# A change to a kernel

A Trainium2 kernel in raw Bass. Each change is traced through the code before it is run; then its result is given, and at the end why.

## The inputs

From the reference program:

~~~python
D_MODEL = 1024
BATCH = 1
SEQ = 512
DEPTH = 2
GRID_W = 64
CTX_LEN = 256
N_MIXERS = 4
EPS = 1e-6
ROPE_THETA = 10000.0
NEG_INF = -1e30
Q_BLOCK = 128
HEAD_DIM = 64
D_FF = -(-(8 * D_MODEL) // (3 * 256)) * 256
SWA_HEADS = D_MODEL // HEAD_DIM
SWA_KV_HEADS = 4
SWA_WINDOW = 128
NA_HEADS = D_MODEL // HEAD_DIM
NA_KH = 8
NA_KW = 16
NA_QCB = 16
NA_SLAB = 2 * NA_KW
POOL_WINDOWS = (2, 4, 8, 16)
POOL_GROUPS = len(POOL_WINDOWS)
POOL_DG = D_MODEL // POOL_GROUPS
MLA_HEADS = 16
MLA_NOPE = 64
MLA_ROPE = 32
MLA_V = 64
MLA_Q_RANK = 256
MLA_KV_RANK = 128
DEPTH_2 = 1
NSA_HEADS = 8
NSA_KV_GROUPS = 2
NSA_HPG = NSA_HEADS // NSA_KV_GROUPS
CMP_STRIDE = 16
CMP_BLOCK = 2 * CMP_STRIDE
CMP_HIDDEN = 256
SEL_BLOCK = 64
SEL_TOPK = 16
SEL_LOCAL = 2
WINDOW = 512
NSA_QBLOCK = 64
DN_HEADS = 8
DN_CONV = 4
DN_CHUNK = 64
REL_BUCKETS = 32
REL_MAX_DIST = 1024
N_EXPERTS = 16
N_GROUPS = 4
EXPERTS_PER_GROUP = N_EXPERTS // N_GROUPS
TOPK_GROUPS = 1
TOPK = 2
D_EXPERT = 512
MOE_BLOCK = 256
def setup_inputs(seed=0):
    out = dict(first_inputs(seed))
    for name, value in second_inputs(seed + 1).items():
        if name != "x":
            out[name + "_2"] = value
    return out
def setup_inputs(seed=0):
    import zlib
    import numpy as np
    out = dict(_drawn_inputs(seed))
    spreads = {}
    factors = {'b_ada': 4.002,
     'g_mix': 8.0,
     'swa_g_q': 8.0,
     'swa_g_k': 8.0,
     'swa_sink': 8.0,
     'na_g_q': 8.0,
     'na_g_k': 8.0,
     'na_rpb': 8.0,
     'rel_bias_2': 8.0,
     'router_b_2': 3.879,
     'ada_b_2': 3.364,
     'norm1_g_2': 8.0,
     'norm2_g_2': 18.497,
     'qk_norm_g_2': 8.0,
     'cmp_pos_2': 8.0,
     'cmp_w1_2': 5.227,
     'cmp_w2_2': 4.178,
     'dn_a_log_2': 4.887,
     'dn_dt_bias_2': 5.21,
     'dn_norm_g_2': 47.952,
     'w_branch_a_2': 3.055}
    for name, (base, spread) in spreads.items():
        noise = np.random.default_rng([zlib.crc32(name.encode()), seed]).standard_normal(out[name].shape)
        drawn = base * np.exp(spread * noise) if base else spread * noise
        out[name] = jnp.asarray(drawn.astype(out[name].dtype))
    for name, factor in factors.items():
        out[name] = (out[name] * factor).astype(out[name].dtype)
    return out
~~~

## The kernel

This version passes the check below. Parts that the changes do not touch are left out, as marked.

~~~python
from contextlib import ExitStack, contextmanager
import numpy as np
import concourse.bass as bass
from concourse import mybir
ALU = mybir.AluOpType
# ... lines 6 to 11 stand in the diff
LAT = 512
CTX = 256
TOK = LAT + CTX
D_FF = 2816
KF = D_FF // P
DH = 64
SCALE = DH ** -0.5
EPS = 1e-6
NEG = -1e30
GRID_W = 64
SWA_KV = 4
BAND = 3 * P
RING = 4
SLAB = KF * P
# ... lines 26 to 31 stand in the diff
IN_Q, IN_KV, IN_GATE, IN_DN, IN_BETA, IN_Z, IN_MERGE = 0, 512, 1280, 1304, 2840, 2856, 3368
def bucket(dist):
    exact = 16
    far = np.maximum(dist, exact).astype(np.float32)
    large = exact + (np.log(far / np.float32(exact)) / np.float32(np.log(1024 / exact)) * np.float32(32 - exact)).astype(np.int32)
    return np.where(dist < exact, np.maximum(dist, 0), np.minimum(large, 31))
def tables():
# ... lines 39 to 58 left out
    for kind, cb in enumerate((0, 1, 3)):
# ... lines 60 to 67 left out
    lev = np.zeros((P, 6, P))
    for n in range(6):
        s = 1 << n
        lev[:, n] = same & (a[:, None] // (2 * s) == a[None, :] // (2 * s)) & (a[:, None] // s % 2 == 1) & (a[None, :] // s % 2 == 0)
    out["lev"] = lev.reshape(P, -1)
    half = np.arange(CHUNK)
    out["tri"] = a[:, None] <= half[None, :]
    out["low"] = a[:, None] > half[None, :]
    out["eye2"] = a[:, None] == half[None, :]
    out["last2"] = same & (a[:, None] == CHUNK - 1)
# ... lines 78 to 83 stand in the diff
        o[32] = dist < 0
        return o
    out["hot_rev"] = hot(511 - np.arange(640))
# ... lines 87 to 93 stand in the diff
    for n in names:
        where[n] = (at, t[n].shape[1])
        at += t[n].shape[1]
    return where, at
class Net:
    def __init__(self, nc, ctx, dram, debug=None):
        self.nc, self.dram, self.stages, self.used = nc, dram, 0, []
        sb = lambda name, shape: ctx.enter_context(nc.sbuf_tensor(name, shape, F32))
        self.h = sb("residual", [P, KD, TOK])
        self.a = sb("normed", [P, KD, TOK])
        self.arena = sb("arena", [P, RING * SLAB + KF * TOK])
        self.ring = self.arena[:, 0:RING * SLAB].rearrange("p (s n) -> p s n", s=RING)
        self.big = self.arena[:, RING * SLAB:]
        self.where, n = pack(RESIDENT)
        self.extras, _ = pack(LOADED)
        self.const = sb("const", [P, n])
        self.vt = sb("vectors", [P, 3, P])
        self.mod = sb("mods", [P, 3, 48, 2])
# ... lines 112 to 117 stand in the diff
        return self.const[0:rows, at:at + n]
    def extra(self, name, rows=P):
        at, n = self.extras[name]
        return self.dram["more_tables"][0:rows, at:at + n]
    @contextmanager
    def stage(self, *names):
        self.stages += 1
        sems = [self.nc.alloc_semaphore(f"{n}_{self.stages}") for n in names]
        if self.used:
            self.nc.clear_and_free_semaphores(self.used)
        with self.nc.Block() as block:
            yield (block, *sems)
        self.used = sems
def newton(nc, dve, rstd, mean, temp, step, at):
    nc.vector.tensor_tensor(temp, rstd, rstd, ALU.mult).then_inc(step, 1)
    dve.wait_ge(step, at + 1)
    nc.vector.scalar_tensor_tensor(out=temp, in0=temp, scalar=-0.5, in1=mean, op0=ALU.mult, op1=ALU.mult).then_inc(step, 1)
    dve.wait_ge(step, at + 2)
    nc.vector.scalar_tensor_tensor(out=rstd, in0=temp, scalar=1.5, in1=rstd, op0=ALU.add, op1=ALU.mult).then_inc(step, 1)
    dve.wait_ge(step, at + 3)
V_BADA, V_GMIX, V_GFFN = 0, 96, 112
V_ADA2, V_N1, V_N2, V_C, V_CC, V_C2 = 0, 48, 56, 64, 72, 80
V_CONV, V_GAIN, V_POS = 0, 48, 57
G_SWA_Q, G_SWA_K, G_NA_Q, G_NA_K, G_QK0, G_DN = 0, 1, 2, 3, 4, 8
def load_inputs(net):
    nc, d = net.nc, net.dram
    rows = net.work[:, 0:3 * P].rearrange("p (s n) -> p s n", s=3)
# ... lines 145 to 147 left out
    with net.stage(*names) as (block, tables_in, rows_in, tokens_in, rows_zero, turned, copied, vecs_done, silu_done):
# ... lines 149 to 162 left out
        for half in range(2):
# ... lines 164 to 173 left out
        def _(sp):
            sp.dma_start(net.const[:], d["tables"]).then_inc(tables_in, 16)
            sp.dma_start(xin, d["x"][0].rearrange("(t p) n -> p t n", p=P)).then_inc(tokens_in, 16)
            sp.dma_start(cin, d["ctx"][0].rearrange("(t p) n -> p t n", p=P)).then_inc(tokens_in, 16)
        @block.gpsimd
        def _(pool):
            nc.gpsimd.memset(rows[:], 0.0).then_inc(rows_zero, 1)
        @block.scalar
        def _(act):
            act.wait_ge(rows_zero, 1)
            for dst, src in loads:
                act.dma_start(dst, src).then_inc(rows_in, 16)
            for g in range(1, 16, 2):
                act.wait_ge(turned, 3 + g + 1)
                n = 4 if g < 8 else 2
                dst = net.h[:, g % 8, 0:LAT] if g < 8 else net.h[:, g % 8, LAT:TOK]
                nc.scalar.activation(dst, net.ps[:, g % 8, 0:n * P], ACT.Copy).then_inc(copied, 1)
            act.wait_ge(vecs_done, 3)
            for n, at in enumerate((V_C, V_CC, V_C2, V_C2)):
                l = 2 if n >= 2 else 0
                for ll in ((0, 1) if n < 2 else (2,)):
                    nc.scalar.activation(net.cond[:, ll, :, n % 2], net.vt[:, 1, at:at + KD], ACT.Silu).then_inc(silu_done, 1)
        @block.tensor
        def _(pe):
            pe.wait_ge(tables_in, 16)
            pe.wait_ge(rows_in, 16 * len(loads))
            for s in range(3):
                nc.tensor.transpose(net.ps[:, s, 0:P], rows[:, s, :], net.c("ident")).then_inc(turned, 1)
            pe.wait_ge(tokens_in, 32)
            for g in range(16):
# ... lines 204 to 207 left out
                src, n = (xin, 4) if g < 8 else (cin, 2)
                for t in range(n):
                    mm = nc.tensor.transpose(net.ps[:, g % 8, t * P:(t + 1) * P], src[:, t, (g % 8) * P:(g % 8 + 1) * P], net.c("ident"))
                mm.then_inc(turned, 1)
        @block.vector
        def _(dve):
            for s in range(3):
                dve.wait_ge(turned, s + 1)
                nc.vector.tensor_copy(net.vt[:, s, :], net.ps[:, s, 0:P]).then_inc(vecs_done, 1)
            for g in range(0, 16, 2):
                dve.wait_ge(turned, 3 + g + 1)
                n = 4 if g < 8 else 2
                dst = net.h[:, g % 8, 0:LAT] if g < 8 else net.h[:, g % 8, LAT:TOK]
                nc.vector.tensor_copy(dst, net.ps[:, g % 8, 0:n * P]).then_inc(copied, 1)
# ... lines 222 to 274 left out
def modulate(net, layer, shift, scales, tokens, permute=False):
# ... lines 276 to 279 left out
    with net.stage("squared", "summed", "mean_done", "ln_done", "rstd_done", "newton_step", "scaled") as (
# ... lines 281 to 299 left out
        def _(pe):
            for c in range(KD):
                pe.wait_ge(squared, c + 1)
                for lo, hi in segs:
                    mm = nc.tensor.matmul(sums[:, lo:hi], net.c("ones"), sq[:, c % 2, lo:hi], start=(c == 0), stop=(c == KD - 1))
                mm.then_inc(summed, 1)
        @block.vector
        def _(dve):
# ... lines 308 to 311 left out
            for c in range(KD):
                if permute:
                    dst = net.a[:, c, 0:LAT].rearrange("p (b r c) -> p r b c", r=8, c=16)
# ... lines 315 to 323 left out
    for first, count in columns:
# ... lines 325 to 333 left out
        for at, count, src in loads:
            sp.dma_start(ring_slab(net, n % RING, k, width)[:, :, at:at + count], src).then_inc(loaded[n % RING], 16)
def slab_counts(slabs):
    total, out = [0] * RING, []
# ... lines 338 to 341 left out
def heads_qk(net, jobs):
# ... lines 343 to 354 left out
    turned = net.ps[:, 6, :]
# ... lines 356 to 359 left out
    with net.stage(*names) as (block, *sems):
        slab_in, (slab_used, squared, summed, mean_done, ln_done, rstd_done, newton_step, normed, rotated, sin_done, cos_done, roped) = sems[:RING], sems[RING:]
        @block.sync
        def _(sp):
            load_slabs(net, sp, slabs, KD, P, slab_in, slab_used)
# ... lines 365 to 414 left out
        def _(dve):
# ... lines 416 to 420 left out
            for n in range(N):
                _, _, gain, dst, t, rope = jobs[n]
# ... lines 423 to 451 left out
def token_major(net, jobs, width, func=ACT.Copy):
# ... lines 453 to 456 left out
    with net.stage(*names) as (block, *sems):
# ... lines 458 to 461 left out
        def _(sp):
            load_slabs(net, sp, slabs, KD, width, slab_in, slab_used)
# ... lines 464 to 478 left out
        def _(act):
            for i in range(0, len(tiles), 2):
                n, _, m, dst = tiles[i]
                act.wait_ge(tile_done, i + 1)
                nc.scalar.activation(dst, net.ps[0:m, i % 8, 0:n_cols[n]], func).then_inc(even_out, 1)
        @block.vector
        def _(dve):
            for i in range(1, len(tiles), 2):
                n, _, m, dst = tiles[i]
                dve.wait_ge(tile_done, i + 1)
                nc.vector.tensor_copy(dst, net.ps[0:m, i % 8, 0:n_cols[n]]).then_inc(odd_out, 1)
class Unit:
    def __init__(self, pair, b, qt, keys, biased, blocks, start=None, gate=None, first=True, last=True):
        self.pair, self.b, self.qt, self.keys, self.biased, self.blocks = pair, b, qt, keys, biased, blocks
        self.start, self.gate, self.first, self.last = start, gate, first, last
        self.lo, self.hi = keys[0][0], keys[-1][0] + keys[-1][1]
        self.steps = 2 + (start is not None) + (gate is not None)
def attention(net, groups, q_in, copies, biases, make_units, buf, out):
    nc = net.nc
    at = [0]
    def take(*shape):
        n = int(np.prod(shape))
        ap = buf[:, at[0]:at[0] + n]
        at[0] += n
        return ap if len(shape) == 1 else ap.rearrange("p (s n) -> p s n", s=shape[0])
# ... lines 504 to 510 left out
    ends = [n for n, u in enumerate(units) if u.b == 1 and u.last]
# ... lines 512 to 515 left out
    turn = net.ps[:, 4:6, :].rearrange("p b n -> p (b n)")
# ... lines 517 to 522 left out
        def _(sp):
            if NB:
                with sp.Fori(0, groups) as g:
                    sp.wait_ge(vector_free, g + 1)
                    for dst, src in biases(g):
                        sp.dma_start(dst, src).then_inc(bias_in, 16)
# ... lines 529 to 558 left out
                            mm = nc.tensor.transpose(turn[0:w, j * P:(j + 1) * P], probs[:, n % 2, lo:lo + w], net.c("ident"))
# ... lines 560 to 575 left out
                        nc.tensor.transpose(back, mixed_heads[:, e % 2, :], net.c("ident")).then_inc(heads_turned, 1)
# ... lines 577 to 659 left out
def gate_of(net, layer, which, n, w):
    return net.mod[:, layer, which * KD + n, w:w + 1]
def project_back(net, w, k_chunks, source, layer, which, tokens, permuted=False):
# ... lines 663 to 670 left out
        slab_in, (product, added, gated) = sems[:RING], sems[RING:]
        @block.sync
        def _(sp):
            load_slabs(net, sp, slabs, k_chunks, P, slab_in, product)
# ... lines 675 to 703 left out
    TURNS = KF // 2
    wv = w.rearrange("(k p) n -> p k n", p=P)
    hidden = net.big.rearrange("p (n t) -> p n t", n=KF)
    silu = net.work[:, 0:2 * TOK].rearrange("p (s n) -> p s n", s=2)
# ... lines 708 to 711 left out
        slab_in, (product, silu_done, pair_done) = sems[:RING], sems[RING:]
# ... lines 713 to 733 left out
        def _(act):
            with act.Fori(0, TURNS) as i:
                for p in range(2):
                    act.wait_ge(product, i * RING + (2 * p + 1))
                    act.wait_ge(pair_done, i * 2 + (p + 1))
                    nc.scalar.activation(silu[:, p, 0:tokens], out(2 * p), ACT.Silu).then_inc(silu_done, 1)
# ... lines 740 to 752 left out
    hidden = net.big.rearrange("p (n t) -> p n t", n=KF)
# ... lines 754 to 772 left out
        def _(sp):
            sp.dma_start(mask, net.extra("swa_mask")).then_inc(mask_in, 16)
            sp.dma_start(sinks, d["swa_sink"].partition_broadcast(P)).then_inc(mask_in, 16)
            sp.wait_ge(mask_in, 32)
        @block.vector
        def _(dve):
            nc.vector.memset(zero, 0.0).then_inc(zeroed, 1)
            dve.wait_ge(zeroed, 1)
# ... lines 781 to 810 left out
    rows = net.big[:, 0:4 * D].rearrange("p (t n) -> p t n", t=4)
    with net.stage("turned", "even_out", "odd_out", "stored") as (block, turned, even_out, odd_out, stored):
        @block.tensor
        def _(pe):
            for i in range(8):
                for c in range(4):
                    mm = nc.tensor.transpose(net.ps[:, i, c * P:(c + 1) * P], net.h[:, 4 * (i % 2) + c, (i // 2) * P:(i // 2 + 1) * P], net.c("ident"))
                mm.then_inc(turned, 1)
        @block.scalar
        def _(act):
            for i in range(0, 8, 2):
                act.wait_ge(turned, i + 1)
                nc.scalar.activation(rows[:, i // 2, 0:BANK], net.ps[:, i, :], ACT.Copy).then_inc(even_out, 1)
        @block.vector
        def _(dve):
            for i in range(1, 8, 2):
                dve.wait_ge(turned, i + 1)
                nc.vector.tensor_copy(rows[:, i // 2, BANK:2 * BANK], net.ps[:, i, :]).then_inc(odd_out, 1)
        @block.sync
        def _(sp):
            for t in range(4):
                sp.wait_ge(even_out, t + 1)
                sp.wait_ge(odd_out, t + 1)
                sp.dma_start(out[0, t * P:(t + 1) * P, :], rows[:, t, :]).then_inc(stored, 16)
            sp.wait_ge(stored, 64)
def program(nc, dram, out, upto=9):
    with ExitStack() as ctx:
        net = Net(nc, ctx, dram)
# ... lines 839 to 847 left out
def prepare_biases(net):
    nc, d = net.nc, net.dram
    na_table = nc.dram_tensor("na_table", (16, 15 * 64), F32, kind="Internal").ap()
    rel_table = nc.dram_tensor("rel_table", (8, 640), F32, kind="Internal").ap()
    net.na_bias = nc.dram_tensor("na_bias", (16, 16, 15 * 48), F32, kind="Internal").ap()
    net.rel_bias = nc.dram_tensor("rel_bias_tiles", (8, P, LAT), F32, kind="Internal").ap()
    raw = net.work[0:16, 0:15 * 31].rearrange("p (r c) -> p r c", c=31)
    wide = net.work[0:16, 512:512 + 15 * 64].rearrange("p (r c) -> p r c", c=64)
# ... lines 856 to 889 left out
        def _(pe):
            pe.wait_ge(scaled, 2)
            for b, (lo, hi) in enumerate(((0, 512), (512, 640))):
                nc.tensor.matmul(net.ps[0:8, b, 0:hi - lo], rel_far, hot[:, lo:hi], start=True, stop=True).then_inc(rel_done, 1)
# ... lines 894 to 900 left out
    modulate(net, 1, 0, (4, 5), TOK, permute=True)
# ... lines 902 to 916 left out
        def _(sp):
            sp.dma_start(mask.rearrange("p k n -> p (k n)"), net.extra("na_mask")).then_inc(mask_in, 16)
            sp.wait_ge(mask_in, 16)
        @block.vector
        def _(dve):
            nc.vector.memset(zero, 0.0).then_inc(zeroed, 1)
            dve.wait_ge(zeroed, 1)
# ... lines 924 to 956 left out
        big = net.big
# ... lines 958 to 985 left out
    rows = net.work[0:32, 512:640]
    carry = net.work[0:32, 640:648].rearrange("p (q b) -> p q b", q=2)
    wide = lambda ap: ap.unsqueeze(1).to_broadcast([P, 8, 4])
# ... lines 989 to 993 left out
        def _(sp):
            sp.dma_start(slab[:, :, 0:24], w[:, :, IN_GATE:IN_GATE + 24]).then_inc(weights_in, 16)
            sp.dma_start(slab[:, :, 24:40], w[:, :, IN_BETA:IN_BETA + 16]).then_inc(weights_in, 16)
            for dst, src in ((alog, d["dn_a_log_2"]), (dtb, d["dn_dt_bias_2"])):
                sp.dma_start(dst, src[0].partition_broadcast(P)).then_inc(consts_in, 16)
# ... lines 999 to 1014 left out
            nc.tensor.transpose(net.ps[0:32, 3, 0:P], sp_.g.rearrange("p c h -> p (c h)"), net.c("ident")).then_inc(g_turned, 1)
            pe.wait_ge(rows_summed, 1)
            nc.tensor.transpose(net.ps[:, 4, 0:32], rows, net.c("ident")[0:32, 0:32]).then_inc(sums_turned, 1)
# ... lines 1018 to 1042 left out
            def linked(ins):
                nonlocal links
                links += 1
                ins.then_inc(link, 1)
                dve.wait_ge(link, links)
# ... lines 1048 to 1086 left out
def compress(net, sp_):
# ... lines 1088 to 1098 left out
    with net.stage(*names) as (block, slab_in, w1_in, w2_in, hot_in, strip_done, strip_out, windows_done, hidden_done, gelu_done,
# ... lines 1100 to 1166 left out
        def _(dve):
# ... lines 1168 to 1175 left out
            for i in range(2):
# ... lines 1177 to 1179 left out
                src = bass.AP(strip.tensor, strip.offset, [list(part), [1, 32], [LAT, 2], [16, N_CMP]])
# ... lines 1181 to 1195 left out
def sparse_attention(net, sp_):
# ... lines 1197 to 1208 left out
    def take(n):
        at[0] += n
        return buf[:, at[0] - n:at[0]]
# ... lines 1212 to 1224 left out
    def units(g):
        out = []
        for pair in range(2):
            for qt in range(4):
                for b in range(2):
                    h, half = 2 * pair + b, slice(b * DH, (b + 1) * DH)
# ... lines 1231 to 1242 left out
def short_convolution(net, sp_):
# ... lines 1244 to 1250 left out
    with net.stage(*names) as (block, *sems):
        slab_in, (product, padded_zero, copied, convolved, silu_done, tap) = sems[:RING], sems[RING:]
        @block.sync
        def _(sp):
            load_slabs(net, sp, slabs, KD, P, slab_in, product)
# ... lines 1256 to 1278 left out
        def _(dve):
            nc.vector.memset(padded, 0.0).then_inc(padded_zero, 1)
            for n in range(N):
# ... lines 1282 to 1284 left out
                weight = lambda j: net.vt[:, 2, V_CONV + j * 12 + n:V_CONV + j * 12 + n + 1]
                to = sums[:, n % 2, :]
# ... lines 1287 to 1291 left out
    with net.stage("squared", "summed", "sum_out", "ln_done", "rstd_done", "newton_step", "normed") as (
# ... lines 1293 to 1295 left out
        total, temp = net.work[:, 5 * LAT:6 * LAT], net.work[:, 6 * LAT:7 * LAT]
# ... lines 1297 to 1311 left out
        def _(pe):
            for n in range(8):
                pe.wait_ge(squared, n + 1)
                if n >= 2:
                    pe.wait_ge(sum_out, n - 1)
                nc.tensor.matmul(net.ps[:, n % 2, :], net.c("blk64"), sq[:, n % 2, :], start=True, stop=True).then_inc(summed, 1)
# ... lines 1318 to 1326 left out
def delta_net(net, sp_):
# ... lines 1328 to 1330 left out
    def take(*shape):
        n = int(np.prod(shape))
        at[0] += n
        ap = buf[:, at[0] - n:at[0]]
        return ap.rearrange("p (h n) -> p h n", h=shape[0]) if len(shape) == 2 else ap
    LEVELS = 6
# ... lines 1337 to 1339 left out
    lev = take(LEVELS, P)
# ... lines 1341 to 1347 left out
    bank = lambda n, w=P: net.ps[:, n, 0:4 * w].rearrange("p (h n) -> p h n", h=4)
# ... lines 1349 to 1357 left out
    with net.stage(*names) as (block, tables_in, zeroed, fixed, chunk_free, diag_ready, running, dist_ready, decayed, grams,
# ... lines 1359 to 1362 left out
        def _(sp):
            sp.dma_start(lev.rearrange("p h n -> p (h n)"), net.extra("lev")).then_inc(tables_in, 16)
# ... lines 1365 to 1392 left out
                    mm = nc.tensor.transpose(bank(2)[:, h], k_bd[:, h, :], net.c("ident"))
# ... lines 1394 to 1436 left out
        def _(dve):
# ... lines 1438 to 1440 left out
            with dve.Fori(0, 8) as c:
                links = 0
                def linked(ins):
                    nonlocal links
                    links += 1
                    ins.then_inc(link, 1)
                    dve.wait_ge(link, c * NL + links)
# ... lines 1448 to 1451 left out
                v.tensor_copy(inv, pairs(net.c("ident"), P))
                v.tensor_copy(inv_t, pairs(net.c("ident"), P)).then_inc(inverse_ready, 1)
# ... lines 1454 to 1463 left out
                for n in range(LEVELS):
# ... lines 1465 to 1479 left out
                    if n < LEVELS - 1:
                        dve.wait_ge(w2_done, c * LEVELS + (n + 1))
                        v.tensor_tensor(mask_x, low_bd, pairs(lev[:, n + 1, :], P), ALU.mult).then_inc(masked, 1)
# ... lines 1483 to 1490 left out
                v.tensor_copy(v_new, bank(3, CHUNK)).then_inc(v_new_ready, 1)
# ... lines 1492 to 1499 left out
                v.tensor_scalar(rowsum, rowsum, 1.0 / DH, EPS, ALU.mult, ALU.add).then_inc(sums_ready, 1)
# ... lines 1501 to 1508 left out
                if links < NL:
                    dve.sem_inc(link, NL - links)
                dve.sem_inc(chunk_free, 1)
def merge_branches(net, sp_):
# ... lines 1513 to 1516 left out
    silu = net.work[:, 0:2 * LAT].rearrange("p (s n) -> p s n", s=2)
    names = [f"slab_in{s}" for s in range(RING)] + ["product", "silu_done", "gated"]
    with net.stage(*names) as (block, *sems):
        slab_in, (product, silu_done, gated) = sems[:RING], sems[RING:]
        @block.sync
        def _(sp):
            load_slabs(net, sp, slabs, KD, P, slab_in, product)
        @block.tensor
        def _(pe):
            for n in range(4):
                pe.wait_ge(slab_in[n], counts[n])
                for k in range(KD):
                    mm = nc.tensor.matmul(net.ps[:, n, :], ring_slab(net, n, KD, P)[:, k, :], net.a[:, k, 0:LAT], start=(k == 0), stop=(k == KD - 1))
                mm.then_inc(product, 1)
        @block.scalar
        def _(act):
            for n in range(4):
                act.wait_ge(product, n + 1)
                if n >= 2:
                    act.wait_ge(gated, n - 1)
                nc.scalar.activation(silu[:, n % 2, :], net.ps[:, n, :], ACT.Silu).then_inc(silu_done, 1)
        @block.vector
        def _(dve):
            for n in range(4):
                dve.wait_ge(silu_done, n + 1)
                nc.vector.scalar_tensor_tensor(out=sp_.yb[:, n, :], in0=sp_.yb[:, n, :], scalar=net.vt[:, 2, V_GAIN + G_DN:V_GAIN + G_DN + 1],
                                               in1=silu[:, n % 2, :], op0=ALU.mult, op1=ALU.mult).then_inc(gated, 1)
# ... lines 1544 to 1548 left out
    with net.stage(*names) as (block, *sems):
        slab_in, (product, sigmoid_done, weighted, merged) = sems[:RING], sems[RING:]
        @block.sync
        def _(sp):
            for n in range(KD):
                for s in range(RING):
                    if n:
                        sp.wait_ge(product, 4 * (n - 1) + s + 1)
                    if s < 2:
                        first = IN_MERGE + s * D + n * P
                        sp.dma_start(ring_slab(net, s, KD, P), wv[:, :, first:first + P]).then_inc(slab_in[s], 16)
# ... lines 1560 to 1562 left out
        def _(pe):
            for n in range(KD):
                for s in range(RING):
# ... lines 1566 to 1568 left out
                    depth, src = (KD, net.a) if s < 2 else (4, (sp_.ya, sp_.yb)[s - 2])
# ... lines 1570 to 1574 left out
        def _(act):
            for n in range(KD):
                for s in range(2):
                    act.wait_ge(product, 4 * n + s + 1)
                    if n >= 2:
                        act.wait_ge(merged, n - 1)
                    nc.scalar.activation(gate[:, 2 * (n % 2) + s, :], net.ps[:, 4 * (n % 2) + s, :], ACT.Sigmoid).then_inc(sigmoid_done, 1)
        @block.vector
        def _(dve):
            for n in range(KD):
                for s in range(2):
                    dve.wait_ge(product, 4 * n + s + 3)
                    dve.wait_ge(sigmoid_done, 2 * n + s + 1)
                    if n:
                        dve.wait_ge(merged, n)
# ... lines 1590 to 1622 stand in the diff
            for t in range(4):
                for k in range(KD):
# ... lines 1625 to 1638 stand in the diff
            links = 0
            def linked(ins):
                nonlocal links
                links += 1
                ins.then_inc(link, 1)
                dve.wait_ge(link, links)
            def first_best(values, n, to):
# ... lines 1646 to 1651 left out
            dve.wait_ge(scored, 1)
# ... lines 1653 to 1658 left out
            linked(v.tensor_reduce(group, sums, AX.X, ALU.max))
            first_best(group, 4, group_one)
            spread = masked.rearrange("p t (g e) -> p t g e", g=4)
            chosen = group_one.unsqueeze(3).to_broadcast([P, 4, 4, 4])
            linked(v.tensor_tensor(spread, member, chosen, ALU.mult))
            linked(v.tensor_scalar(group_one, group_one, -1.0, 1e30, ALU.add, ALU.mult))
            linked(v.tensor_tensor(spread, spread, chosen, ALU.add))
# ... lines 1666 to 1757 stand in the diff
    sparse_attention(net, sp_)
    short_convolution(net, sp_)
    delta_net(net, sp_)
    merge_branches(net, sp_)
# ... lines 1762 to 1769 stand in the diff
          "cmp_w2_2", "dn_conv_w_2", "dn_a_log_2", "dn_dt_bias_2", "dn_norm_g_2", "w_branch_a_2", "w_branch_b_2", "w_out_2",
          "moe_w_gate_2", "moe_w_up_2", "moe_w_down_2"]
def kernel(**inputs):
    import concourse.bacc as bacc
    from concourse.bass_utils import run_bass_kernel_spmd
    nc = bacc.Bacc("TRN2", target_bir_lowering=False, num_devices=1)
# ... lines 1776 to 1784 left out
~~~

## The check

Each version is built for the chip and then run in the instruction-level simulator with its race detector on. The run must end, and the outputs must be finite and agree with the reference within bounds. A version can fail by a data race, a semaphore race, a deadlock, NaN or inf, wrong values, a read of memory that it has not written, or a refusal by the build. The simulator fills memory that was never written with NaN and refuses most reads of bytes that still belong to an earlier tile. The race detector takes semaphore waits and drains, with what follows from them, as order. Queue order serves between TensorE's matmuls and transposes, except in the row-tile case below; on another engine it does not order a compute instruction's write after an earlier compute instruction's read, whatever the distance. It also counts as data races, when nothing orders them, two engines on one PSUM bank and 32-partition quadrant, reads included; two matmuls from different row tiles of one tiling mode into one bank and quadrant; and two Pool instructions in which different Q7 cores both read or both write the same 16 partitions, the cores being counted from each operand's start partition. A wait on an engine's compute instruction covers its earlier compute instructions. Most reads of SBUF or PSUM bytes last written under another tensor's name are refused, padding included.

## Change 1, to the kernel above

~~~diff
--- before.py
+++ after.py
@@ -6,6 +6,7 @@
 ACT = mybir.ActivationFunctionType
 AX = mybir.AxisListType
 F32 = mybir.dt.float32
+I32 = mybir.dt.int32
 P = 128
 D = 1024
 KD = D // P
@@ -26,6 +27,7 @@
 BANK = 512
 N_EXP = 16
 D_EXP = 512
+BLOCKS = 2 * LAT // P + N_EXP
 CHUNK = 64
 N_CMP = LAT // 16 - 1
 GDN_H = 8
@@ -78,6 +80,9 @@
     out["cmp_ok"] = (np.arange(4)[None, :] * P + i[:, None] >= 31)
     out["eps"] = np.full((P, 1), EPS)
     out["iota16"] = np.arange(16) + np.zeros((P, 1))
+    out["upper"] = i[:, None] < i[None, :]
+    out["blocks"] = np.arange(BLOCKS) + np.zeros((P, 1))
+    out["tokens"] = np.arange(4)[None, :] * P + i[:, None]
     def hot(dist):
         o = np.zeros((P, dist.size))
         o[:32] = (bucket(dist)[None, :] == np.arange(32)[:, None]) & (dist >= 0)[None, :]
@@ -87,7 +92,7 @@
     out["hot_fwd"] = hot(np.arange(992) - 511)
     return {k: np.ascontiguousarray(v, np.float32) for k, v in out.items()}
 RESIDENT = ["ident", "ones", "blk64", "rot", "cos", "sin", "tri", "low", "eye2", "last2", "cmp_ok", "iota16", "eps"]
-LOADED = ["lev", "swa_mask", "na_mask", "hot_rev", "hot_fwd"]
+LOADED = ["upper", "blocks", "tokens", "lev", "swa_mask", "na_mask", "hot_rev", "hot_fwd"]
 def pack(names):
     t = tables()
     at, where = 0, {}
@@ -112,6 +117,12 @@
         self.vec = sb("scales", [P, 9, KD])
         self.cond = sb("cond", [P, 3, KD, 2])
         self.work = sb("work", [P, 3840])
+        self.share = sb("shares", [P, 4, 2])
+        self.slot_tokens = sb("slot_tokens", [P, BLOCKS + 2])
+        integers = lambda name, shape: ctx.enter_context(nc.sbuf_tensor(name, shape, I32))
+        self.slots = integers("slots", [P, 8])
+        self.block_expert = integers("block_expert", [P, BLOCKS])
+        self.rows_wanted = integers("rows_wanted", [P, 2])
         self.ps = ctx.enter_context(nc.psum_tensor("ps", [P, 8, BANK], F32))
     def c(self, name, rows=P):
         at, n = self.where[name]
@@ -1590,33 +1601,60 @@
                     nc.vector.tensor_tensor(parts[:, s, :], gate[:, 2 * (n % 2) + s, :], net.ps[:, 4 * (n % 2) + 2 + s, :], ALU.mult).then_inc(weighted, 1)
                 dve.wait_ge(weighted, 2 * n + 2)
                 nc.vector.tensor_tensor(sp_.merged[:, n, :], parts[:, 0, :], parts[:, 1, :], ALU.add).then_inc(merged, 1)
-def route(net, sp_):
+def route(net):
     nc, d = net.nc, net.dram
-    net.expert_weights = nc.dram_tensor("expert_weights", (N_EXP, LAT), F32, kind="Internal").ap()
+    net.token_rows = nc.dram_tensor("token_rows", (LAT, D), F32, kind="Internal").ap()
+    slot_table = nc.dram_tensor("slot_table", ((BLOCKS + 2) * P, 1), F32, kind="Internal").ap()
     at = [0]
     def take(*shape):
         n = int(np.prod(shape))
         at[0] += n
         ap = net.work[:, at[0] - n:at[0]]
-        return ap.rearrange("p (t n) -> p t n", t=4) if n > 4 else ap
+        return ap.rearrange("p (t n) -> p t n", t=4) if len(shape) == 2 else ap
     rw = net.ring[:, 0, 0:KD * N_EXP].rearrange("p (k n) -> p k n", k=KD)
     rb = net.ring[:, 1, 0:N_EXP]
-    score, sel, duo, group, best, hit, index, masked, one, two, weight = (
+    tabs = net.ring[:, 2, 0:P + BLOCKS + 4]
+    upper, block_no, token_no = tabs[:, 0:P], tabs[:, P:P + BLOCKS], tabs[:, P + BLOCKS:]
+    table = net.ring[0:BLOCKS + 2, 3, 0:P]
+    score, sel, duo, group, best, hit, index, masked, one, two, both = (
         take(4, N_EXP), take(4, N_EXP), take(4, 24), take(4, 4), take(4), take(4, N_EXP), take(4, N_EXP), take(4, N_EXP),
         take(4, N_EXP), take(4, N_EXP), take(4, N_EXP))
     group_one = take(4, 4)
-    rows = net.work[0:N_EXP, 1024:1024 + LAT]
+    ends, ends_b, used = take(N_EXP), take(N_EXP), take(N_EXP)
+    place, slot = take(4, N_EXP), take(4, 2)
+    reached, expert = take(BLOCKS * N_EXP), take(BLOCKS)
+    rows = net.big[:, 0:4 * D].rearrange("p (t n) -> p t n", t=4)
     iota = lambda n: net.c("iota16")[:, 0:n].unsqueeze(1).to_broadcast([P, 4, n])
     wide = lambda ap, n: ap.unsqueeze(2).to_broadcast([P, 4, n])
-    with net.stage("weights_in", "logits", "scored", "link", "turned", "rows_done", "stored") as (
-            block, weights_in, logits, scored, link, turned, rows_done, stored):
+    names = ("weights_in", "tables_in", "logits", "scored", "link", "both_ready", "counted", "rows_turned", "rows_copied",
+             "rows_stored", "table_zero", "table_clear", "slots_ready", "scattered", "table_in", "table_turned")
+    with net.stage(*names) as (block, weights_in, tables_in, logits, scored, link, both_ready, counted, rows_turned, rows_copied,
+                               rows_stored, table_zero, table_clear, slots_ready, scattered, table_in, table_turned):
         @block.sync
         def _(sp):
             sp.dma_start(rw, d["router_w_2"].rearrange("(k p) n -> p k n", p=P)).then_inc(weights_in, 16)
             sp.dma_start(rb, d["router_b_2"].partition_broadcast(P)).then_inc(weights_in, 16)
-            sp.wait_ge(rows_done, 1)
-            sp.dma_start(net.expert_weights, rows).then_inc(stored, 16)
-            sp.wait_ge(stored, 16)
+            first = net.extras["upper"][0]
+            sp.dma_start(tabs, d["more_tables"][:, first:first + P + BLOCKS + 4]).then_inc(tables_in, 16)
+            sp.wait_ge(table_zero, 1)
+            by_block = slot_table.rearrange("(j p) o -> j (p o)", p=P)
+            sp.dma_start(by_block, table).then_inc(table_clear, 16)
+            for t in range(4):
+                sp.wait_ge(rows_copied, 2 * t + 2)
+                sp.dma_start(net.token_rows[t * P:(t + 1) * P], rows[:, t, :]).then_inc(rows_stored, 16)
+            sp.wait_ge(scattered, 8 * 16)
+            sp.dma_start(table, by_block).then_inc(table_in, 16)
+            sp.wait_ge(rows_stored, 4 * 16)
+        @block.gpsimd
+        def _(pool):
+            nc.gpsimd.memset(table, 0.0).then_inc(table_zero, 1)
+            pool.wait_ge(tables_in, 16)
+            pool.wait_ge(table_clear, 16)
+            pool.wait_ge(slots_ready, 1)
+            for t in range(4):
+                for w in range(2):
+                    nc.gpsimd.indirect_dma_start(slot_table, bass.IndirectOffsetOnAxis(net.slots[:, 2 * t + w:2 * t + w + 1], 0),
+                                                 token_no[:, t:t + 1], None).then_inc(scattered, 16)
         @block.tensor
         def _(pe):
             pe.wait_ge(weights_in, 32)
@@ -1625,14 +1663,31 @@
                     mm = nc.tensor.matmul(net.ps[:, 0, t * N_EXP:(t + 1) * N_EXP], net.a[:, k, t * P:(t + 1) * P], rw[:, k, :],
                                           start=(k == 0), stop=(k == KD - 1))
             mm.then_inc(logits, 1)
-            pe.wait_ge(link, LINKS)
+            for n in range(8):
+                if n >= 4:
+                    pe.wait_ge(rows_copied, n - 3)
+                for k in range(4):
+                    mm = nc.tensor.transpose(net.ps[:, 4 + n % 4, k * P:(k + 1) * P],
+                                             net.a[:, n % 2 * 4 + k, n // 2 * P:(n // 2 + 1) * P], net.c("ident"))
+                mm.then_inc(rows_turned, 1)
+            pe.wait_ge(tables_in, 16)
+            pe.wait_ge(both_ready, 1)
             for t in range(4):
-                mm = nc.tensor.transpose(net.ps[0:N_EXP, 1, t * P:(t + 1) * P], weight[:, t, :], net.c("ident"))
-            mm.then_inc(turned, 1)
+                for s in range(t + 1):
+                    nc.tensor.matmul(net.ps[:, 1, t * N_EXP:(t + 1) * N_EXP], upper if s == t else net.c("ones"), both[:, s, :],
+                                     start=(s == 0), stop=(s == t))
+            for s in range(4):
+                mm = nc.tensor.matmul(net.ps[:, 2, 0:N_EXP], net.c("ones"), both[:, s, :], start=(s == 0), stop=(s == 3))
+            mm.then_inc(counted, 1)
+            pe.wait_ge(table_in, 16)
+            nc.tensor.transpose(net.ps[:, 3, 0:BLOCKS + 2], table, net.c("ident")[0:BLOCKS + 2, 0:BLOCKS + 2]).then_inc(table_turned, 1)
         @block.scalar
         def _(act):
             act.wait_ge(logits, 1)
             nc.scalar.activation(score, net.ps[:, 0, 0:4 * N_EXP].rearrange("p (t n) -> p t n", t=4), ACT.Sigmoid).then_inc(scored, 1)
+            for n in range(8):
+                act.wait_ge(rows_turned, n + 1)
+                nc.scalar.activation(rows[:, n // 2, n % 2 * BANK:(n % 2 + 1) * BANK], net.ps[:, 4 + n % 4, :], ACT.Copy).then_inc(rows_copied, 1)
         @block.vector
         def _(dve):
             v = nc.vector
@@ -1666,92 +1721,182 @@
             first_best(masked, N_EXP, one)
             linked(v.scalar_tensor_tensor(out=masked, in0=one, scalar=-2e30, in1=masked, op0=ALU.mult, op1=ALU.add))
             first_best(masked, N_EXP, two)
-            linked(v.tensor_tensor(one, one, two, ALU.add))
-            linked(v.tensor_tensor(weight, one, score, ALU.mult))
-            linked(v.tensor_reduce(best, weight, AX.X, ALU.add))
+            v.tensor_tensor(both, one, two, ALU.add).then_inc(both_ready, 1)
+            linked(v.tensor_tensor(masked, one, score, ALU.mult))
+            linked(v.tensor_reduce(net.share[:, :, 0], masked, AX.X, ALU.add))
+            linked(v.tensor_tensor(masked, two, score, ALU.mult))
+            linked(v.tensor_reduce(net.share[:, :, 1], masked, AX.X, ALU.add))
+            linked(v.tensor_tensor(best, net.share[:, :, 0], net.share[:, :, 1], ALU.add))
             linked(v.reciprocal(best, best))
-            linked(v.tensor_tensor(weight, weight, wide(best, N_EXP), ALU.mult))
-            assert links == LINKS, links
-            dve.wait_ge(turned, 1)
-            v.tensor_copy(rows, net.ps[0:N_EXP, 1, :]).then_inc(rows_done, 1)
-LINKS = 30
+            linked(v.tensor_tensor(net.share[:], net.share[:], wide(best, 2), ALU.mult))
+            dve.wait_ge(counted, 1)
+            count = net.ps[:, 2, 0:N_EXP]
+            linked(v.tensor_scalar(used, count, 0.0, None, ALU.is_gt))
+            for m in range(1, 4):
+                linked(v.scalar_tensor_tensor(out=used, in0=count, scalar=float(m * P), in1=used, op0=ALU.is_gt, op1=ALU.add))
+            src, dst = used, ends
+            for step in (1, 2, 4, 8):
+                v.tensor_copy(dst[:, 0:step], src[:, 0:step])
+                linked(v.tensor_tensor(dst[:, step:], src[:, step:], src[:, 0:N_EXP - step], ALU.add))
+                src, dst = dst, (ends_b if dst is ends else ends)
+            total, start = src, dst
+            linked(v.tensor_tensor(start, total, used, ALU.subtract))
+            linked(v.scalar_tensor_tensor(out=place, in0=start.unsqueeze(1).to_broadcast([P, 4, N_EXP]), scalar=float(P),
+                                          in1=net.ps[:, 1, 0:4 * N_EXP].rearrange("p (t n) -> p t n", t=4), op0=ALU.mult, op1=ALU.add))
+            linked(v.tensor_tensor(one, one, place, ALU.mult))
+            linked(v.tensor_tensor(two, two, place, ALU.mult))
+            v.tensor_reduce(slot[:, :, 0], one, AX.X, ALU.add)
+            linked(v.tensor_reduce(slot[:, :, 1], two, AX.X, ALU.add))
+            v.tensor_copy(net.slots[:].rearrange("p (t w) -> p t w", w=2), slot).then_inc(slots_ready, 1)
+            grid = reached.rearrange("p (j e) -> p j e", e=N_EXP)
+            linked(v.tensor_tensor(grid, total.unsqueeze(1).to_broadcast([P, BLOCKS, N_EXP]),
+                                   block_no.unsqueeze(2).to_broadcast([P, BLOCKS, N_EXP]), ALU.is_le))
+            linked(v.tensor_reduce(expert, grid, AX.X, ALU.add))
+            v.tensor_scalar(net.block_expert[:], expert, float(N_EXP - 1), None, ALU.min)
+            dve.wait_ge(table_turned, 1)
+            v.tensor_copy(net.slot_tokens[:], net.ps[:, 3, 0:BLOCKS + 2])
 def experts(net):
     nc, d = net.nc, net.dram
+    net.slot_rows = nc.dram_tensor("slot_rows", (BLOCKS * P, D), F32, kind="Internal").ap()
     HC = D_EXP // P
     SIZE = 2 * KD * D_EXP + HC * D
     place = [net.arena[:, n * SIZE:(n + 1) * SIZE] for n in range(2)]
     wg = [p[:, 0:KD * D_EXP].rearrange("p (k n) -> p k n", k=KD) for p in place]
     wu = [p[:, KD * D_EXP:2 * KD * D_EXP].rearrange("p (k n) -> p k n", k=KD) for p in place]
     wd = [p[:, 2 * KD * D_EXP:].rearrange("p (k n) -> p k n", k=HC) for p in place]
-    rest = net.arena[:, 2 * SIZE:]
-    hidden = rest[:, 0:HC * LAT].rearrange("p (k n) -> p k n", k=HC)
-    weight = rest[:, HC * LAT:HC * LAT + 2 * LAT].rearrange("p (s n) -> p s n", s=2)
-    silu = net.work[:, 0:2 * LAT].rearrange("p (s n) -> p s n", s=2)
-    up = net.work[:, 2 * LAT:4 * LAT].rearrange("p (s n) -> p s n", s=2)
+    spare = net.a.rearrange("p k t -> p (k t)")
+    gathered = net.work[:, 0:2 * D].rearrange("p (s n) -> p s n", s=2)
+    silu, hidden = net.work[:, 2 * D:2 * D + BANK], net.work[:, 2 * D + BANK:2 * D + 2 * BANK]
+    x = spare[:, 0:2 * D].rearrange("p (s n) -> p s n", s=2)
+    y = spare[:, 2 * D:4 * D].rearrange("p (s n) -> p s n", s=2)
+    bank2 = lambda n: net.ps[:, n:n + 2, :].rearrange("p b n -> p (b n)")
     mats = [d[n][0].rearrange("e (k p) n -> e p k n", p=P) for n in ("moe_w_gate_2", "moe_w_up_2", "moe_w_down_2")]
-    TURNS = N_EXP // 2
-    names = ("expert_in0", "expert_in1", "up_done", "silu_done", "weighted", "hidden_done", "down_done", "added", "expert_done")
-    with net.stage(*names) as (block, in0, in1, up_done, silu_done, weighted, hidden_done, down_done, added, expert_done):
+    TURNS = BLOCKS // 2
+    names = ("expert_in0", "expert_in1", "wanted", "gather_go", "gathered_in", "turned", "x_copied", "gate_done", "up_done",
+             "silu_done", "hidden_done", "down_done", "y_copied", "stored")
+    with net.stage(*names) as (block, in0, in1, wanted, gather_go, gathered_in, turned, x_copied, gate_done, up_done,
+                               silu_done, hidden_done, down_done, y_copied, stored):
         expert_in = (in0, in1)
         @block.sync
         def _(sp):
             with sp.Fori(0, TURNS) as i:
                 for s in range(2):
-                    sp.wait_ge(expert_done, i * 2 + (s + 1))
-                    e = bass.ds(i * 2 + s, 1)
+                    e = bass.ds(sp.value_load(net.block_expert[0:1, bass.ds(i * 2 + s, 1)], min_val=0, max_val=N_EXP - 1), 1)
+                    sp.wait_ge(down_done, i * 2 + (s + 1))
                     for dst, src in zip((wg[s], wu[s], wd[s]), mats):
                         sp.dma_start(dst.unsqueeze(1), src[e].rearrange("e p k n -> p e k n")).then_inc(expert_in[s], 16)
-                    sp.dma_start(weight[:, s, :].unsqueeze(1), net.expert_weights[e].partition_broadcast(P)).then_inc(expert_in[s], 16)
+        @block.gpsimd
+        def _(pool):
+            def gather(s):
+                nc.gpsimd.indirect_dma_start(gathered[:, s, :], None, net.token_rows,
+                                             bass.IndirectOffsetOnAxis(net.rows_wanted[:, s:s + 1], 0)).then_inc(gathered_in, 16)
+            with pool.Fori(0, TURNS) as i:
+                for s in range(2):
+                    pool.wait_ge(wanted, i * 2 + (s + 1))
+                    pool.wait_ge(turned, i * 2 + (s + 1))
+                    pool.sem_inc(gather_go, 1)
+                    gather(s)
+            pool.wait_ge(wanted, BLOCKS + 1)
+            pool.wait_ge(turned, BLOCKS + 1)
+            gather(0)
         @block.tensor
         def _(pe):
+            def turn(s):
+                for k in range(KD):
+                    mm = nc.tensor.transpose(bank2(0)[:, k * P:(k + 1) * P], gathered[:, s, k * P:(k + 1) * P], net.c("ident"))
+                mm.then_inc(turned, 1)
+            pe.sem_inc(turned, 2)
+            pe.sem_inc(down_done, 2)
+            pe.wait_ge(gathered_in, 16)
+            turn(0)
             with pe.Fori(0, TURNS) as i:
                 for s in range(2):
-                    pe.wait_ge(expert_in[s], (i + 1) * 64)
-                    for f in range(HC):
-                        pe.wait_ge(hidden_done, i * (2 * HC) + (s * HC + f + 1))
-                        for b, w in enumerate((wg[s], wu[s])):
+                    pe.wait_ge(expert_in[s], (i + 1) * 48)
+                    pe.wait_ge(x_copied, i * 2 + (s + 1))
+                    pe.wait_ge(hidden_done, i * 2 + (s + 1))
+                    for bank, w, done in ((2, wg[s], gate_done), (3, wu[s], up_done)):
+                        for f in range(HC):
                             for k in range(KD):
-                                mm = nc.tensor.matmul(net.ps[:, 2 * (f % 2) + b, :], w[:, k, f * P:(f + 1) * P], net.a[:, k, 0:LAT],
-                                                      start=(k == 0), stop=(k == KD - 1))
-                            mm.then_inc(up_done, 1)
-                    pe.wait_ge(hidden_done, i * (2 * HC) + (s * HC + HC + 2))
-                    for n in range(KD):
-                        pe.wait_ge(added, i * (2 * KD) + (s * KD + n + 1))
+                                mm = nc.tensor.matmul(net.ps[:, bank, f * P:(f + 1) * P], w[:, k, f * P:(f + 1) * P],
+                                                      x[:, s, k * P:(k + 1) * P], start=(k == 0), stop=(k == KD - 1))
+                        mm.then_inc(done, 1)
+                    pe.wait_ge(gathered_in, (i * 2 + (s + 2)) * 16)
+                    turn(1 - s)
+                    pe.wait_ge(hidden_done, i * 2 + (s + 2))
+                    pe.wait_ge(y_copied, i * 2 + (s + 1))
+                    for half in range(2):
                         for k in range(HC):
-                            mm = nc.tensor.matmul(net.ps[:, 4 + n % 4, :], wd[s][:, k, n * P:(n + 1) * P], hidden[:, k, :],
-                                                  start=(k == 0), stop=(k == HC - 1))
-                        mm.then_inc(down_done, 1)
+                            mm = nc.tensor.matmul(net.ps[:, 4 + 2 * s + half, :], hidden[:, k * P:(k + 1) * P],
+                                                  wd[s][:, k, half * BANK:(half + 1) * BANK], start=(k == 0), stop=(k == HC - 1))
+                    mm.then_inc(down_done, 1)
         @block.scalar
         def _(act):
+            act.sem_inc(stored, 32)
+            act.wait_ge(turned, 3)
+            nc.scalar.activation(x[:, 0, :], bank2(0), ACT.Copy).then_inc(x_copied, 1)
             with act.Fori(0, TURNS) as i:
                 for s in range(2):
-                    for f in range(HC):
-                        act.wait_ge(up_done, i * (4 * HC) + (s * 2 * HC + 2 * f + 1))
-                        act.wait_ge(hidden_done, i * (2 * HC) + (s * HC + f + 1))
-                        nc.scalar.activation(silu[:, f % 2, :], net.ps[:, 2 * (f % 2), :], ACT.Silu).then_inc(silu_done, 1)
-        @block.vector
-        def _(dve):
-            dve.sem_inc(hidden_done, 2)
-            dve.sem_inc(added, 4)
-            dve.sem_inc(expert_done, 2)
+                    act.wait_ge(gate_done, i * 2 + (s + 1))
+                    act.wait_ge(hidden_done, i * 2 + (s + 1))
+                    nc.scalar.activation(silu, net.ps[:, 2, :], ACT.Silu).then_inc(silu_done, 1)
+                    act.wait_ge(turned, i * 2 + (s + 4))
+                    nc.scalar.activation(x[:, 1 - s, :], bank2(0), ACT.Copy).then_inc(x_copied, 1)
+                    act.wait_ge(y_copied, i * 2 + (s + 3))
+                    act.dma_start(net.slot_rows[bass.ds((i * 2 + s) * P, P)], y[:, s, :]).then_inc(stored, 16)
+            act.wait_ge(stored, (BLOCKS + 2) * 16)
+        @block.vector
+        def _(dve):
+            def want(s, block_no):
+                nc.vector.tensor_scalar(net.rows_wanted[:, s:s + 1], net.slot_tokens[:, block_no], 1.0, None, ALU.mult).then_inc(wanted, 1)
+            dve.sem_inc(hidden_done, 1)
+            dve.sem_inc(y_copied, 2)
+            want(0, slice(0, 1))
+            want(1, slice(1, 2))
             with dve.Fori(0, TURNS) as i:
                 for s in range(2):
-                    dve.wait_ge(expert_in[s], (i + 1) * 64)
-                    for f in range(HC):
-                        n = s * HC + f
-                        dve.wait_ge(silu_done, i * (2 * HC) + (n + 1))
-                        nc.vector.tensor_tensor(up[:, f % 2, :], silu[:, f % 2, :], weight[:, s, :], ALU.mult).then_inc(weighted, 1)
-                        dve.wait_ge(weighted, i * (2 * HC) + (n + 1))
-                        dve.wait_ge(up_done, i * (4 * HC) + (2 * n + 2))
-                        nc.vector.tensor_tensor(hidden[:, f, :], up[:, f % 2, :], net.ps[:, 2 * (f % 2) + 1, :], ALU.mult).then_inc(hidden_done, 1)
-                    for n in range(KD):
-                        dve.wait_ge(down_done, i * (2 * KD) + (s * KD + n + 1))
-                        if n == 0:
-                            dve.wait_ge(added, i * (2 * KD) + (s * KD + 4))
-                        nc.vector.scalar_tensor_tensor(out=net.h[:, n, 0:LAT], in0=net.ps[:, 4 + n % 4, :], scalar=gate_of(net, 2, 5, n, 0),
-                                                       in1=net.h[:, n, 0:LAT], op0=ALU.mult, op1=ALU.add).then_inc(added, 1)
-                    dve.wait_ge(added, i * (2 * KD) + (s * KD + KD + 4))
-                    dve.sem_inc(expert_done, 1)
+                    dve.wait_ge(gathered_in, (i * 2 + (s + 1)) * 16)
+                    want(s, bass.ds(i * 2 + (s + 2), 1))
+                    dve.wait_ge(silu_done, i * 2 + (s + 1))
+                    dve.wait_ge(up_done, i * 2 + (s + 1))
+                    nc.vector.tensor_tensor(hidden, silu, net.ps[:, 3, :], ALU.mult).then_inc(hidden_done, 1)
+                    dve.wait_ge(down_done, i * 2 + (s + 3))
+                    dve.wait_ge(stored, (i * 2 + (s + 1)) * 16)
+                    nc.vector.tensor_copy(y[:, s, :], bank2(4 + 2 * s)).then_inc(y_copied, 1)
+def combine(net):
+    nc = net.nc
+    rows = net.arena[:, 0:8 * D].rearrange("p (n m) -> p n m", n=8)
+    with net.stage("rows_in", "first_done", "summed", "turned") as (block, rows_in, first_done, summed, turned):
+        @block.gpsimd
+        def _(pool):
+            for n in range(8):
+                nc.gpsimd.indirect_dma_start(rows[:, n, :], None, net.slot_rows,
+                                             bass.IndirectOffsetOnAxis(net.slots[:, n:n + 1], 0)).then_inc(rows_in, 16)
+        @block.tensor
+        def _(pe):
+            for t in range(4):
+                pe.wait_ge(summed, t + 1)
+                for k in range(KD):
+                    mm = nc.tensor.transpose(net.ps[:, 2 * t + k // 4, k % 4 * P:(k % 4 + 1) * P], rows[:, 2 * t, k * P:(k + 1) * P], net.c("ident"))
+                mm.then_inc(turned, 1)
+        @block.vector
+        def _(dve):
+            def add(t):
+                for k in range(KD):
+                    to = net.h[:, k, t * P:(t + 1) * P]
+                    nc.vector.scalar_tensor_tensor(out=to, in0=net.ps[:, 2 * t + k // 4, k % 4 * P:(k % 4 + 1) * P],
+                                                   scalar=gate_of(net, 2, 5, k, 0), in1=to, op0=ALU.mult, op1=ALU.add)
+            dve.wait_ge(rows_in, 8 * 16)
+            for t in range(4):
+                one, two = rows[:, 2 * t, :], rows[:, 2 * t + 1, :]
+                nc.vector.tensor_scalar(one, one, net.share[:, t, 0:1], None, ALU.mult).then_inc(first_done, 1)
+                dve.wait_ge(first_done, t + 1)
+                nc.vector.scalar_tensor_tensor(out=one, in0=two, scalar=net.share[:, t, 1:2], in1=one, op0=ALU.mult,
+                                               op1=ALU.add).then_inc(summed, 1)
+                if t >= 1:
+                    dve.wait_ge(turned, t)
+                    add(t - 1)
+            dve.wait_ge(turned, 4)
+            add(3)
 def second_block(net, upto=9):
     d, sp_ = net.dram, Sparse(net)
     modulate(net, 2, 0, (7,), LAT)
@@ -1762,8 +1907,9 @@
     project_back(net, d["w_out_2"][0], KD, lambda k: sp_.merged[:, k, :], 2, 2, LAT)
     if upto > 2:
         modulate(net, 2, 3, (8,), LAT)
-        route(net, sp_)
+        route(net)
         experts(net)
+        combine(net)
 INPUTS = ["x", "c", "ctx", "c_ctx", "w_ada", "b_ada", "g_mix", "g_ffn", "w_gate_up", "w_down", "swa_w_qkv", "swa_g_q", "swa_g_k",
           "swa_sink", "swa_w_o", "na_w_qkv", "na_g_q", "na_g_k", "na_rpb", "na_w_o", "c_2", "rel_bias_2", "router_w_2",
           "router_b_2", "ada_w_2", "ada_b_2", "norm1_g_2", "norm2_g_2", "w_in_2", "qk_norm_g_2", "cmp_pos_2", "cmp_w1_2",
~~~

### Trace

1. Hunks in order.
- Constants `I32`, `BLOCKS = 2 * LAT // P + N_EXP` = 24.
- Tables `upper` (128 columns), `blocks` (24), `tokens` (4), placed first in `LOADED`.
- `Net` gains `share`, `slot_tokens` [P,26], `slots`, `block_expert`, `rows_wanted`.
- `route`: DRAM `token_rows` and `slot_table`, ring slots 2 and 3, `big` rows, PSUM banks 0-7, a Pool scatter, new semaphores.
- `experts`: loop over 24 blocks with Pool gathers, `net.a` reused for x and y, banks 0-7, fourteen semaphores.
- `combine`: new stage, eight gathers, banks 0-7, updates `net.h`.
- `second_block`: calls them.

2. Space. New SBUF is 8+26+8+24+2 = 68 words, 272 bytes per partition: small. `work` use in `route`: 628 for the eleven arrays, then 16, 48, 64, 8, 384, 24 = 1172 of 3840. Arena in `experts`: SIZE = 8192+4096 = 12288, doubled 24576 of 28160. `spare` holds 6144 words, 4096 used. All fit.

3. Does `tabs` line up with the file? `upper`, `blocks`, `tokens` start at column 0 and take 128+24+4 = 156, matching `P + BLOCKS + 4`. The code that builds `more_tables` is left out.

4. Routing counts. `upper[k,i] = k < i` as stationary gives the number of earlier tokens in the tile, and `ones` adds tiles s < t. The contents of `ones` are left out; its use as a sum in `modulate` fits. Groups in bank 1 run one after another, so each start clears bits of finished groups only. `used` counts ceil(count/128) up to 4 blocks. Steps 1, 2, 4, 8 alternate `ends`, `ends_b`, `ends`, `ends_b`, so `total` is `ends_b` and `start` is `ends`. Each unlinked `tensor_copy` precedes a linked add, whose wait covers it. Total blocks stay below 24.

5. Does the Vector engine read `block_no` unordered with its load? It has no `tables_in` wait, but `dve.wait_ge(counted, 1)` follows PE's `pe.wait_ge(tables_in, 16)`. Ordered through PE. PSUM operands: `place` has one PSUM input (bank 1), `used` one (bank 2). Legal.

6. The table round trip. Memset, `table_zero`, clear DMA, `table_clear`, Pool scatters, `scattered` 8*16 = 128, SP reload into `table`, `table_in`, transpose into bank 3. The reload overwrites what the clear read, and the chain through Pool orders it. The 128 needs all eight scatters, so no partial count meets it. Destinations are distinct slots. Whether the detector sees a scatter's actual addresses is not shown.

7. Rows. PE transposes n = 0..7 into banks 4+n%4; n = 4 waits `rows_copied` 1, n = 7 waits 4. SP waits 2, 4, 6, 8 before its stores and finally `rows_stored` 64, all four. Closed.

8. Stage end. `block_expert` and `slot_tokens` have no increments; they rest on the block's end, whose code is not printed. `load_inputs` likewise leaves its last `copied` unwaited.

9. `experts`, PE and data buffers. Block n = 2i+s. `turned` and `down_done` start at 2, `hidden_done` at 1, `y_copied` at 2, `stored` at 32. SP for block n waits `down_done` n+1, so block n-2 has finished with that weight slot. PE waits `x_copied` n+1 before overwriting banks 0-1 in `turn`; ACT waits `turned` n+4 = 2+(n+2), meaning turn n+1 has finished. Down n waits `hidden_done` n+2 and `y_copied` n+1, so bank pair 4+2s is free. At n = 0: 2 and 1; at n = 11: 13 and 12; at n = 23: 25 and 24. `hidden` is rewritten after `up_done` n+1, which PE reaches after down n-1. No PSUM bank meets two engines here.

10. Liveness. Wants: 2 + 24 = 26; the last gather needs `wanted` 25 and `turned` 25. PE's last wait is (23+2)*16 = 400 on `gathered_in`, and 25 gathers give 400. ACT ends at `stored` 26*16 = 416 = 32 + 24*16. No cycle appears. All 24 blocks of `slot_rows` are written, and unused slots hold token 0, so no unwritten bytes are gathered.

11. How many gathers are in flight when `gathered_in` is waited on at intermediate values? Gather n waits `wanted` n+1 and `turned` n+1. With `pe.sem_inc(turned, 2)` and both initial `want` calls, gather 0 needs 1 and 1, gather 1 needs 2 and 2: neither depends on gather 0 landing. `pool.sem_inc(gather_go, 1)` has no waiter and orders nothing. Both DMAs increment the same `gathered_in`, and PE does `pe.wait_ge(gathered_in, 16)` and then `turn(0)` reads `gathered[:, 0, :]`.

12. Can a gather 1 increment meet that wait? The Trainium skill's DMA page says each of up to 16 engines posts its own +1 when its share lands, and that with two DMAs in flight on one semaphore a wait for the first can pass on the second's early completions; it calls for one semaphore per in-flight slot. It also denies order between DMAs of the same queue. So 16 may be, say, 12 from gather 0 and 4 from gather 1. Nothing in the code separates them: gather 1's gate, `turned` 2, is already met before PE's wait. `expert_in[s]` and `loaded[n % RING]` are split by slot; `gathered_in` is not.

13. Later trips. At n = 11 the Vector engine waits `gathered_in` 12*16 = 192 for gather 11; gather 12 needs `wanted` 13, supplied by `want` in block 10, and `turned` 13, supplied by turn 10. It can be in flight beside gather 11. The same mix applies, and it also releases `want(s, ...)`, which overwrites offsets gather 11 may still read.

14. `stored` has the same form. In block n the wait (n+1)*16 with 32 at the start asks for n-1 stores, 0..n-2. Store n-1 can be outstanding at that time: ACT issues it once `y_copied` reaches n+2, without waiting for store n-2. Its increments can fill the count before `y[:, s, :]` is free. A second instance of the same fault.

15. `combine`. `dve.wait_ge(rows_in, 8 * 16)` is the full total, so sharing is harmless there. `first_done` t+1 orders the scale before the add; PE waits `summed` t+1 and uses banks 2t and 2t+1; `add(t-1)` waits `turned` t. Closed.

16. Weighing. Routing, liveness and PSUM ownership close on printed lines. The open fault is the shared counter: `pe.wait_ge(gathered_in, 16)` with gathers 0 and 1 both outstanding, met before the `stored` case. It exists on every run because both gates are open at the start. A detector should report it as a wait that different increments can meet; the early read of `gathered` would be the data race behind it. The doubt left is whether the simulator treats gathers from one queue as completing in order. The forecast is a semaphore race in `experts`.

Verdict before the run: it fails with a semaphore race (chance of passing: 24 in 100).

### Result

The version failed with a semaphore race.

~~~text
SemaphoreRace: DVE (I-13727) waits for semaphore $104 gathered_in_36 >= 16, which can be met by Pool (I-12931) (incremented it to 16) and also by Pool (I-12939) (incremented it to 32): on hardware the wait may pass after either.
~~~

## Trying a fix

Steps 11 to 14 found this. The message names the Vector wait `gathered_in_36 >= 16`, I-13727, rather than PE's; Pool's I-12931 and I-12939, gathers 0 and 1, can both meet it. One semaphore per slot is needed, for `stored` too.

~~~diff
--- before.py
+++ after.py
@@ -1773,9 +1773,11 @@
     mats = [d[n][0].rearrange("e (k p) n -> e p k n", p=P) for n in ("moe_w_gate_2", "moe_w_up_2", "moe_w_down_2")]
     TURNS = BLOCKS // 2
-    names = ("expert_in0", "expert_in1", "wanted", "gather_go", "gathered_in", "turned", "x_copied", "gate_done", "up_done",
-             "silu_done", "hidden_done", "down_done", "y_copied", "stored")
-    with net.stage(*names) as (block, in0, in1, wanted, gather_go, gathered_in, turned, x_copied, gate_done, up_done,
-                               silu_done, hidden_done, down_done, y_copied, stored):
+    names = ("expert_in0", "expert_in1", "wanted", "gather_go", "gathered_in0", "gathered_in1", "turned", "x_copied", "gate_done", "up_done",
+             "silu_done", "hidden_done", "down_done", "y_copied", "stored0", "stored1")
+    with net.stage(*names) as (block, in0, in1, wanted, gather_go, gathered0, gathered1, turned, x_copied, gate_done, up_done,
+                               silu_done, hidden_done, down_done, y_copied, stored0, stored1):
         expert_in = (in0, in1)
+        gathered_in = (gathered0, gathered1)
+        stored = (stored0, stored1)
         @block.sync
         def _(sp):
@@ -1790,5 +1792,5 @@
             def gather(s):
                 nc.gpsimd.indirect_dma_start(gathered[:, s, :], None, net.token_rows,
-                                             bass.IndirectOffsetOnAxis(net.rows_wanted[:, s:s + 1], 0)).then_inc(gathered_in, 16)
+                                             bass.IndirectOffsetOnAxis(net.rows_wanted[:, s:s + 1], 0)).then_inc(gathered_in[s], 16)
             with pool.Fori(0, TURNS) as i:
                 for s in range(2):
@@ -1808,5 +1810,5 @@
             pe.sem_inc(turned, 2)
             pe.sem_inc(down_done, 2)
-            pe.wait_ge(gathered_in, 16)
+            pe.wait_ge(gathered_in[0], 16)
             turn(0)
             with pe.Fori(0, TURNS) as i:
@@ -1821,5 +1823,5 @@
                                                       x[:, s, k * P:(k + 1) * P], start=(k == 0), stop=(k == KD - 1))
                         mm.then_inc(done, 1)
-                    pe.wait_ge(gathered_in, (i * 2 + (s + 2)) * 16)
+                    pe.wait_ge(gathered_in[1 - s], (i + (s + 1)) * 16)
                     turn(1 - s)
                     pe.wait_ge(hidden_done, i * 2 + (s + 2))
@@ -1832,5 +1834,6 @@
         @block.scalar
         def _(act):
-            act.sem_inc(stored, 32)
+            act.sem_inc(stored[0], 16)
+            act.sem_inc(stored[1], 16)
             act.wait_ge(turned, 3)
             nc.scalar.activation(x[:, 0, :], bank2(0), ACT.Copy).then_inc(x_copied, 1)
@@ -1843,6 +1846,7 @@
                     nc.scalar.activation(x[:, 1 - s, :], bank2(0), ACT.Copy).then_inc(x_copied, 1)
                     act.wait_ge(y_copied, i * 2 + (s + 3))
-                    act.dma_start(net.slot_rows[bass.ds((i * 2 + s) * P, P)], y[:, s, :]).then_inc(stored, 16)
-            act.wait_ge(stored, (BLOCKS + 2) * 16)
+                    act.dma_start(net.slot_rows[bass.ds((i * 2 + s) * P, P)], y[:, s, :]).then_inc(stored[s], 16)
+            act.wait_ge(stored[0], (TURNS + 1) * 16)
+            act.wait_ge(stored[1], (TURNS + 1) * 16)
         @block.vector
         def _(dve):
@@ -1855,5 +1859,5 @@
             with dve.Fori(0, TURNS) as i:
                 for s in range(2):
-                    dve.wait_ge(gathered_in, (i * 2 + (s + 1)) * 16)
+                    dve.wait_ge(gathered_in[s], (i + 1) * 16)
                     want(s, bass.ds(i * 2 + (s + 2), 1))
                     dve.wait_ge(silu_done, i * 2 + (s + 1))
@@ -1861,5 +1865,5 @@
                     nc.vector.tensor_tensor(hidden, silu, net.ps[:, 3, :], ALU.mult).then_inc(hidden_done, 1)
                     dve.wait_ge(down_done, i * 2 + (s + 3))
-                    dve.wait_ge(stored, (i * 2 + (s + 1)) * 16)
+                    dve.wait_ge(stored[s], (i + 1) * 16)
                     nc.vector.tensor_copy(y[:, s, :], bank2(4 + 2 * s)).then_inc(y_copied, 1)
 def combine(net):
~~~

Gather n+2 follows the Vector wait for gather n through `wanted` and PE's wait through `turned`; store n follows its slot's wait through `y_copied`. Thirteen gathers give slot 0 the 208 that PE finally asks, and twelve stores plus 16 give each `stored` 208. The stage takes two more semaphores. The main risk is a second fault, such as in the later indirect reads, that the first message hid. Chance of passing: 77 in 100.

The patched version passed the check.

The run confirms the counts and shows no second fault behind the first; it was in the simulator, and the patched version was not run on a chip. The patch cures the fault and keeps both gathers and both stores in flight. The split of `stored` was never run apart from that of `gathered_in`, so the pass does not prove that the check would have asked for it.

## Why change 1 failed

The rule is in the message, and the Trainium skill's DMA page backs it: engines finish independently, so a later transfer's increments can fill an earlier one's count, and each in-flight slot needs its own semaphore. Before the change `experts` had no gathers, and its loads counted on `expert_in[s]`, one semaphore per slot.

A chip could be harmed: the page reports stale reads observed on trn2, in one test program, from this pattern. Here PE could transpose part of `gathered` too early (not run).

The trace in hindsight. The forecast was right. Steps 11 and 12 decided it, by showing both gates open before either gather lands. Step 16 put PE's `pe.wait_ge(gathered_in, 16)` first, while the message names the Vector engine's wait for the same 16; the cause is the same. Step 16 also says that routing closes on printed lines, while steps 3 and 4 lean on lines left out. The pattern that step 14 names in `stored` is gone in the patched version: `stored[s]` starts at 16, and the wait `(i + 1) * 16` asks for i stores of that slot. Step 16's doubt about completion order is settled for this wait: the checker does not take the two gathers' increments of the shared semaphore as ordered by their queue. Step 6's scatter addresses raised no objection in the patched version. Steps 3, 4 and 8 rest partly on left-out lines: the filling of `more_tables`, the contents of `ones`, the block's end and the unseen part of `load_inputs`.

To carry over. When double-buffered DMAs are added, check whether a second transfer can be issued without being ordered after a wait that shows the first has landed; if so, a running total on one shared semaphore does not identify the first, and each in-flight slot needs its own semaphore, unless the wait asks for the full total of all of them.
